# A change to a kernel

A Trainium2 kernel in Tile for eight cores. Each change is traced through the code before it is run; then its result is given, and at the end why.

## The reference

~~~python
import jax, jax.numpy as jnp
from jax import lax
import numpy as np
D_MODEL = 1024
BATCH = 1
SEQ = 512
DEPTH = 1
CHUNK = 64
POOL_WINDOWS = (2, 4, 8, 16)
POOL_GROUPS = len(POOL_WINDOWS)
D_POOL = D_MODEL // 2
POOL_GC = D_POOL // POOL_GROUPS
RWKV_HEAD = 64
D_RWKV = D_MODEL
RWKV_HEADS = D_RWKV // RWKV_HEAD
D_DECAY_LORA = 64
D_AAA_LORA = 64
D_GATE_LORA = 160
D_FF = 4 * D_MODEL
N_BRANCH = 2
D_SHIFTED = 3 * D_RWKV + D_DECAY_LORA + D_AAA_LORA + D_GATE_LORA
D_IN = D_POOL + D_SHIFTED + N_BRANCH * D_MODEL
SHIFT_SPLITS = (D_RWKV, 2 * D_RWKV, 3 * D_RWKV, 3 * D_RWKV + D_DECAY_LORA,
                3 * D_RWKV + D_DECAY_LORA + D_AAA_LORA)
ALPHA = (2 * DEPTH) ** 0.25
BETA = (8 * DEPTH) ** -0.25
LN_EPS = 1e-5
GN_EPS = 64e-5
kernel_name = "hybrid_pool_rwkv7_adaln_deepnorm"
def layer_norm(x, g, b, eps):
    xf = x.astype(jnp.float32)
    mu = jnp.mean(xf, axis=-1, keepdims=True)
    var = jnp.mean(jnp.square(xf - mu), axis=-1, keepdims=True)
    return (xf - mu) * lax.rsqrt(var + eps) * g.astype(jnp.float32) + b.astype(jnp.float32)
def token_shift(p):
    return jnp.pad(p, ((0, 0), (1, 0), (0, 0)))[:, :-1]
def multiscale_pool(u):
    b, s, _ = u.shape
    ug = u.astype(jnp.float32).reshape(b, s, POOL_GROUPS, POOL_GC)
    cs = jnp.cumsum(ug, axis=1)
    count = jnp.arange(1, s + 1, dtype=jnp.float32)
    outs = []
    for gi, w in enumerate(POOL_WINDOWS):
        cg = cs[:, :, gi]
        lag = jnp.pad(cg[:, : s - w], ((0, 0), (w, 0), (0, 0)))
        cnt = jnp.minimum(count, float(w))
        outs.append((cg - lag) / cnt[None, :, None] - ug[:, :, gi])
    return jnp.stack(outs, axis=2)
def pool_branch(u, pool_mix, pool_scale, w_up):
    b, s, _ = u.shape
    m = multiscale_pool(u)
    m = jnp.einsum('bsgc,gcd->bsgd', m, pool_mix.astype(jnp.float32)).reshape(b, s, D_POOL)
    m = (m * pool_scale.astype(jnp.float32)).astype(u.dtype)
    return m @ w_up
def wkv7_scan(r, decay, k, v, kk, a):
    b, s, h, n = r.shape
    def to_chunks(z):
        return jnp.moveaxis(z, 1, 0).reshape(s // CHUNK, CHUNK, b, h, n)
    seqs = tuple(to_chunks(z) for z in (r, decay, k, v, -kk, kk * a))
    def step(state, inp):
        r_t, w_t, k_t, v_t, a_t, b_t = inp
        sa = jnp.einsum('bhvk,bhk->bhv', state, a_t)
        state = (state * w_t[:, :, None, :] + sa[..., None] * b_t[:, :, None, :]
                 + v_t[..., None] * k_t[:, :, None, :])
        return state, jnp.einsum('bhvk,bhk->bhv', state, r_t)
    def chunk_step(state, chunk_inp):
        return lax.scan(step, state, chunk_inp)
    state0 = jnp.zeros((b, h, n, n), jnp.float32)
    _, out = lax.scan(chunk_step, state0, seqs)
    return jnp.moveaxis(out.reshape(s, b, h, n), 0, 1)
def rwkv7_branch(ps, mu, w0, w_decay_up, a0, w_aaa_up, w_gate_up, k_k, k_a, r_k, gn_g, gn_b, w_up):
    b, s, _ = ps.shape
    xs = ps + (token_shift(ps) - ps) * mu
    r, k, v, xw, xa, xg = jnp.split(xs, SHIFT_SPLITS, axis=-1)
    w = -jax.nn.softplus(-(w0 + jnp.tanh(xw) @ w_decay_up)) - 0.5
    decay = jnp.exp(-jnp.exp(w.astype(jnp.float32)))
    a = jax.nn.sigmoid(a0 + xa @ w_aaa_up)
    g = jax.nn.sigmoid(xg) @ w_gate_up
    def heads(z):
        return z.astype(jnp.float32).reshape(b, s, RWKV_HEADS, RWKV_HEAD)
    kk = heads(k * k_k)
    kk = kk / jnp.maximum(jnp.linalg.norm(kk, axis=-1, keepdims=True), 1e-12)
    k = k * (1 + (a - 1) * k_a)
    rh, kh, vh = heads(r), heads(k), heads(v)
    o = wkv7_scan(rh, heads(decay), kh, vh, kk, heads(a))
    o = layer_norm(o, gn_g.reshape(RWKV_HEADS, RWKV_HEAD), gn_b.reshape(RWKV_HEADS, RWKV_HEAD), GN_EPS)
    o = o + jnp.sum(rh * kh * r_k.astype(jnp.float32), axis=-1, keepdims=True) * vh
    o = (o.reshape(b, s, D_RWKV) * g.astype(jnp.float32)).astype(ps.dtype)
    return o @ w_up
def setup_float32(seed: int = 0) -> dict:
    key = jax.random.key(0)
    ks = jax.random.split(key, 28)
    L = DEPTH
    def nrm(k, shape, scale):
        return jax.random.normal(k, shape, jnp.float32) * scale
    return {
        "x": nrm(ks[0], (BATCH, SEQ, D_MODEL), 1.0),
        "c": nrm(ks[1], (BATCH, D_MODEL), 1.0),
        "w_ada": nrm(ks[2], (L, D_MODEL, 6 * D_MODEL), 0.5 * D_MODEL ** -0.5),
        "b_ada": nrm(ks[3], (L, 6 * D_MODEL), 0.02),
        "w_in": nrm(ks[4], (L, D_MODEL, D_IN), D_MODEL ** -0.5),
        "mu_shift": jax.random.uniform(ks[5], (L, D_SHIFTED), jnp.float32),
        "pool_mix": nrm(ks[6], (L, POOL_GROUPS, POOL_GC, POOL_GC), POOL_GC ** -0.5),
        "pool_scale": 1.0 + nrm(ks[7], (L, D_POOL), 0.1),
        "w_pool_up": nrm(ks[8], (L, D_POOL, D_MODEL), D_POOL ** -0.5),
        "w0": jax.random.uniform(ks[9], (L, D_RWKV), jnp.float32, -4.0, 1.0),
        "w_decay_up": nrm(ks[10], (L, D_DECAY_LORA, D_RWKV), 0.5 * D_DECAY_LORA ** -0.5),
        "a0": nrm(ks[11], (L, D_RWKV), 0.5),
        "w_aaa_up": nrm(ks[12], (L, D_AAA_LORA, D_RWKV), 0.5 * D_AAA_LORA ** -0.5),
        "w_gate_up": nrm(ks[13], (L, D_GATE_LORA, D_RWKV), D_GATE_LORA ** -0.5),
        "k_k": 0.85 + nrm(ks[14], (L, D_RWKV), 0.05),
        "k_a": 1.0 + nrm(ks[15], (L, D_RWKV), 0.05),
        "r_k": nrm(ks[16], (L, RWKV_HEADS, RWKV_HEAD), 0.1),
        "gn_g": 1.0 + nrm(ks[17], (L, D_RWKV), 0.05),
        "gn_b": nrm(ks[18], (L, D_RWKV), 0.02),
        "w_rwkv_up": nrm(ks[19], (L, D_RWKV, D_MODEL), D_RWKV ** -0.5),
        "w_out": nrm(ks[20], (L, D_MODEL, D_MODEL), BETA * D_MODEL ** -0.5),
        "ln1_g": 1.0 + nrm(ks[21], (L, D_MODEL), 0.05),
        "ln1_b": nrm(ks[22], (L, D_MODEL), 0.02),
        "w_ff1": nrm(ks[23], (L, D_MODEL, D_FF), D_MODEL ** -0.5),
        "w_ff2": nrm(ks[24], (L, D_FF, D_MODEL), BETA * D_FF ** -0.5),
        "ln2_g": 1.0 + nrm(ks[25], (L, D_MODEL), 0.05),
        "ln2_b": nrm(ks[26], (L, D_MODEL), 0.02),
    }
def reference_float32(x, c, w_ada, b_ada, w_in, mu_shift, pool_mix, pool_scale, w_pool_up, w0, w_decay_up,
              a0, w_aaa_up, w_gate_up, k_k, k_a, r_k, gn_g, gn_b, w_rwkv_up, w_out, ln1_g, ln1_b,
              w_ff1, w_ff2, ln2_g, ln2_b):
    cond = jax.nn.silu(c)
    for l in range(DEPTH):
        mod = (cond @ w_ada[l] + b_ada[l])[:, None, :]
        sh1, sc1, gt1, sh2, sc2, gt2 = jnp.split(mod, 6, axis=-1)
        h = x * (1 + sc1) + sh1
        p = h @ w_in[l]
        p_pool, p_rwkv, p_gate = jnp.split(p, (D_POOL, D_POOL + D_SHIFTED), axis=-1)
        y_pool = pool_branch(p_pool, pool_mix[l], pool_scale[l], w_pool_up[l])
        y_rwkv = rwkv7_branch(p_rwkv, mu_shift[l], w0[l], w_decay_up[l], a0[l], w_aaa_up[l],
                              w_gate_up[l], k_k[l], k_a[l], r_k[l], gn_g[l], gn_b[l], w_rwkv_up[l])
        g_pool, g_rwkv = jnp.split(jax.nn.sigmoid(p_gate), 2, axis=-1)
        mixed = (g_pool * y_pool + g_rwkv * y_rwkv) @ w_out[l]
        x = layer_norm(ALPHA * x + (1 + gt1) * mixed, ln1_g[l], ln1_b[l], LN_EPS).astype(x.dtype)
        h = x * (1 + sc2) + sh2
        f = jnp.square(jax.nn.relu(h @ w_ff1[l])) @ w_ff2[l]
        x = layer_norm(ALPHA * x + (1 + gt2) * f, ln2_g[l], ln2_b[l], LN_EPS).astype(x.dtype)
    return x
_drawn_inputs = setup_float32
def setup_float32(seed=0):
    import zlib
    import numpy as np
    out = dict(_drawn_inputs(seed))
    spreads = {}
    factors = {'w_decay_up': 5.059,
     'k_k': 8.0,
     'k_a': 5.424,
     'gn_g': 7.825,
     'gn_b': 28.394,
     'ln1_b': 2.713,
     'ln2_b': 2.806,
     'pool_scale': 3.348}
    for name, (base, spread) in spreads.items():
        noise = np.random.default_rng([zlib.crc32(name.encode()), seed]).standard_normal(out[name].shape)
        drawn = base * np.exp(spread * noise) if base else spread * noise
        out[name] = __import__('jax').numpy.asarray(drawn.astype(out[name].dtype))
    for name, factor in factors.items():
        out[name] = (out[name] * factor).astype(out[name].dtype)
    return out
def setup_inputs():
    return {k: jnp.asarray(v).astype(jnp.bfloat16) for k, v in setup_float32(0).items()}
def reference(**inputs):
    out = reference_float32(**{k: v.astype(jnp.float32) for k, v in inputs.items()})
    return jax.tree.map(lambda v: v.astype(jnp.bfloat16), out)
~~~

## The kernel

This version passes the check below. Parts that the changes do not touch are left out, as marked.

~~~python
import math
import numpy as np
import concourse.bass as bass
import concourse.tile as tile
from concourse import mybir
AF = mybir.ActivationFunctionType
ALU = mybir.AluOpType
BF = mybir.dt.bfloat16
F32 = mybir.dt.float32
AX = ("core_a", "core_b", "hbm")
GROUPS = [list(range(8))]
ALPHA = 2.0 ** 0.25
LN_EPS = 1e-5
GN_EPS = 64e-5
E05 = math.exp(-0.5)
NBIAS = 8
def input_shard_spec():
    return {
        "c": (None, AX),
        "w_ada": (None, AX, None),
        "w0": (None, AX), "a0": (None, AX), "k_k": (None, AX), "k_a": (None, AX),
        "r_k": (None, AX, None), "gn_g": (None, AX), "gn_b": (None, AX),
        "w_decay_up": (None, None, AX), "w_aaa_up": (None, None, AX), "w_gate_up": (None, None, AX),
        "w_ff1": (None, None, AX), "w_ff2": (None, AX, None),
    }
def _consts():
    i = np.arange(128)
    same_head = (i[:, None] // 64) == (i[None, :] // 64)
    ident = np.eye(128)
    ones_h = same_head.astype(np.float64)
    cen = ident - same_head / 64.0
    j64 = same_head / 64.0
    p = (i % 64)[:, None]
    f = np.arange(64)[None, :]
    blk = lambda n: (p // n) == (f // n)
    low = (f < p)
    up = (p < f)
    upi = (p <= f)
    d_ = low & blk(16)
    dT = up & blk(16)
    e1T = up & blk(32) & ~blk(16)
    e2T = up & ~blk(32)
    id2 = (p == f)
    cols = [ones_h, cen, j64, np.ones((128, 128)) / 1024.0]
    cols += [m.astype(np.float64) for m in (d_, dT, e1T, e2T, up, upi, id2)]
    return ident, np.concatenate(cols, axis=1)
def kernel(tc, ins, outs):
    nc = tc.nc
    import ml_dtypes
    bf16 = ml_dtypes.bfloat16
    ident_np, cb_np = _consts()
    t_ident = nc.inline_tensor(ident_np.astype(bf16), name="c_ident")
    t_cb = nc.inline_tensor(cb_np.astype(bf16), name="c_cb")
    sm = np.ones((128, 8, 64), np.float32)
    sm[:, :, 0] = 0.0
    inv = np.zeros((8, 4, 64), np.float32)
# ... lines 57 to 63 stand in the diff
        cnt = [0]
        stack = ExitStack()
        cur = [stack.enter_context(tc.sbuf_pool(name="phase_a", bufs=1))]
        def sb(shape, dt=BF, tag=None, bufs=1):
            cnt[0] += 1
            if tag:
                return cur[0].tile(shape, dt, name=f"t{cnt[0]}", tag=tag, bufs=bufs)
            return cur[0].tile(shape, dt, name=f"t{cnt[0]}")
        def kp(shape, dt=BF):
            cnt[0] += 1
            return keep.tile(shape, dt, name=f"k{cnt[0]}")
        def ps(shape, dt=F32):
            cnt[0] += 1
            return pp.tile(shape, dt, name=f"p{cnt[0]}", tag="ps", bufs=8)
        def const(val):
            t = kp([128, 1], F32)
            P_.memset(t[:], val)
            return t
        pid_s = SY.partition_id()
        pid_v = V.partition_id()
        def after(d, *gates):
            for g in gates:
                if g is not None:
                    tc.add_manual_dep(d.ins, g.ins.name, mybir.DependencyInfo(mybir.DependencyClass.Sync, mybir.DependencyReason.DATA), reason="load order")
            return d
# ... lines 89 to 149 stand in the diff
                d = after(SY.dma_start(**kw), gate, hist[-2])
                hist.append(d)
            for s in range(2):
                ld(out=wgt[:, s], in_=dcols(3872 + s * 1024))
            ld(out=wada2[:, 0:2048], in_=ins["w_ada"][0][:, 2048:4096])
            ld(out=wada2[:, 2048:4096], in_=ins["w_ada"][0][:, 4096:6144])
# ... lines 156 to 163 stand in the diff
                for h in range(4):
                    ld(out=w[:, h * 2:h * 2 + 2], in_=ins[nm][0][h * 256:(h + 1) * 256].rearrange("(k p) c -> p k c", p=128))
            for h in range(2):
                ld(out=wf1[:, h * 4:h * 4 + 4], in_=ins["w_ff1"][0][h * 512:(h + 1) * 512].rearrange("(k p) c -> p k c", p=128))
            for h in range(2):
                ld(out=wf2[:, h * 2:h * 2 + 2], in_=ins["w_ff2"][0][h * 256:(h + 1) * 256].rearrange("(k p) c -> p k c", p=128))
        ones_h, cen, j64, onesm = (cb[:, i * 128:(i + 1) * 128] for i in range(4))
        mD, mDT, mE1T, mE2T, mUP, mUPI, mID = (cb[:, 512 + i * 64:512 + (i + 1) * 64] for i in range(7))
        bc8 = lambda m: m.unsqueeze(1).to_broadcast([128, 8, 64])
        c05 = const(0.5)
        c_lneps = const(LN_EPS)
        c_gneps = const(GN_EPS)
        c_nb = const(1e-28 * 2.0 ** 30)
        c_15 = const(15.0 * math.log(2.0))
        smask = sb([128, 8, 64], F32)
        P_.memset(smask[:], 1.0)
        P_.memset(smask[:, :, 0:1], 0.0)
        def gather(dst, src, pattern, rearr=False):
            with tc.collective(replica_groups=GROUPS, shared_outs=[dst], sems=1) as cc:
                (r,) = cc.sems
                if rearr:
                    inc = cc.remote_dma_broadcast_einops(dst, src, remote_sem=r, rearrange=pattern)
# ... lines 186 to 195 stand in the diff
            p = ps([128, 512])
            for j in range(n):
                T_.matmul(p[:, j:j + 1], lhsT=w[:, j * 128:(j + 1) * 128], rhs=cond[:], start=True, stop=True)
            part = sb([128, n], F32)
            g = V.tensor_copy(part[:], p[:, 0:n])
            if n == 16:
                loads1(g)
            allp = sb([128, 8, n], F32)
            gather(allp[:], part[:], "R p f -> S p R f")
            tot = sb([128, n], F32)
            V.tensor_reduce(out=tot[:], in_=allp[:].rearrange("p r j -> p j r"), axis=mybir.AxisListType.X, op=ALU.add)
            return tot
        mod1 = modpart(wada, 16)
        ptr = ps([128, 128], BF)
        T_.transpose(ptr[:], prow[:], ident[:])
        pc = kp([128, 128], F32)
        V.tensor_copy(pc[:], ptr[:])
        col = lambda i: pc[:, i:i + 1]
        bada = lambda s: pc[:, 49 + 8 * s:49 + 8 * s + 8]
        sh1 = sb([128, 8], F32)
# ... lines 216 to 263 stand in the diff
        loa4 = loa[:].rearrange("p r (m t) -> p r m t", m=3)
# ... lines 265 to 271 stand in the diff
            t = sb([128, 513], F32, tag="f513", bufs=3)
            P_.memset(t[:, 0:1], 0.0)
            S_.activation(t[:, 1:513], p[:], AF.Copy, scale=col(i))
            o = sb([128, 512], dt)
            V.scalar_tensor_tensor(out=o[:], in0=p[:], scalar=omu[:, i:i + 1], in1=t[:, 0:512], op0=ALU.mult, op1=ALU.add)
            return o
        k0 = shifted(wk, 1)
        ksq = sb([128, 512])
        S_.activation(ksq[:], k0[:], AF.Square, scale=col(5))
        v0 = shifted(wv, 2)
        r0 = shifted(wr, 0)
        pz = ps([128, 512])
# ... lines 284 to 321 stand in the diff
        V.tensor_tensor(out=kkn[:], in0=kk[:], in1=rim[:], op=ALU.mult)
# ... lines 323 to 329 stand in the diff
        V.tensor_tensor(out=kt[:], in0=k2[:], in1=E3[:], op=ALU.mult)
        rt = sb([128, 512])
        V.tensor_tensor(out=rt[:], in0=r0[:], in1=E1[:], op=ALU.mult)
        HS = (slice(0, 64), slice(64, 128))
        cs = lambda c: slice(c * 64, c * 64 + 64)
        def pairs(terms, dt=F32):
            p = ps([128, 8, 64], dt)
            for c in range(8):
                for h in range(2):
                    for i, (l, r) in enumerate(terms):
                        T_.matmul(p[HS[h], c, :], lhsT=l(h, c), rhs=r(h, c), start=i == 0, stop=i == len(terms) - 1)
            return p
        ch_ = lambda t: (lambda h, c: t[HS[h], cs(c)])
        tm = lambda t: (lambda h, c: t[HS[h], c, :])
        idm = lambda h, c: ident[HS[h], HS[h]]
        def masked(p, m):
            o = sb([128, 8, 64])
            V.tensor_tensor(out=o[:], in0=p[:], in1=bc8(m), op=ALU.mult)
            return o
        def evac(p, eng, rot=True):
            o = sb([128, 8, 64], tag="ev", bufs=8) if rot else sb([128, 8, 64])
            if eng is S_:
                S_.copy(o[:], p[:])
            else:
                V.tensor_copy(o[:], p[:])
            return o
        abT = pairs([(ch_(bt), ch_(at))])
        DT = masked(abT, mDT)
        ab = pairs([(ch_(at), ch_(bt))])
        D = masked(ab, mD)
        E1T = masked(abT, mE1T)
        E2T = masked(abT, mE2T)
        FT = sb([128, 8, 64])
        P_.tensor_tensor(out=FT[:], in0=DT[:], in1=bc8(mID), op=ALU.add)
        akT = masked(pairs([(ch_(kt), ch_(at))]), mUP)
        def trans(src):
            p = ps([128, 8, 64], BF)
            for c in range(8):
                for h in range(2):
                    T_.transpose(p[HS[h], c, :], src[HS[h], cs(c)], ident[HS[h], HS[h]])
# ... lines 370 to 390 left out
        X2 = evac(pairs([(tm(E2T), tm(N2))]), V)
        MT = evac(pairs([(idm, tm(N2T)), (tm(X2), tm(N2T))]), V)
        rbT = masked(pairs([(ch_(bt), ch_(rt))]), mUPI)
        rkT = masked(pairs([(ch_(kt), ch_(rt))]), mUPI)
        WU = sb([128, 8, 128])
        for hf in range(2):
            p = ps([128, 4, 128])
            for c4 in range(4):
                c = hf * 4 + c4
                for h in range(2):
                    T_.matmul(p[HS[h], c4, :], lhsT=MT[HS[h], c, :], rhs=Z[HS[h], c, :], start=True, stop=True)
            if hf:
                S_.copy(WU[:, 4:8, :], p[:])
            else:
                V.tensor_copy(WU[:, 0:4, :], p[:])
        W1 = lambda h, c: WU[HS[h], c, 0:64]
        U0 = lambda h, c: WU[HS[h], c, 64:128]
        Gm = evac(pairs([(idm, idm), (W1, tm(btt))]), V, False)
        pH = pairs([(tm(btt), U0), (tm(ktt), tm(vt))])
        Hh = sb([128, 8, 64], F32)
        V.tensor_tensor(out=Hh[:], in0=pH[:], in1=PT[:].to_broadcast([128, 8, 64]), op=ALU.mult)
        QT = evac(pairs([(idm, ch_(rt)), (W1, tm(rbT))]), S_, False)
        Sst = sb([128, 8, 64])
        V.tensor_copy(Sst[:, 1, :], Hh[:, 0, :])
        po = ps([128, 8, 64])
        pch = ps([128, 8, 64])
        for c in range(8):
            if 1 <= c < 7:
                for h in range(2):
                    T_.matmul(pch[HS[h], c, :], lhsT=Gm[HS[h], c, :], rhs=Sst[HS[h], c, :], start=True, stop=True)
                V.scalar_tensor_tensor(out=Sst[:, c + 1, :], in0=pch[:, c, :], scalar=PT[:, c, :], in1=Hh[:, c, :], op0=ALU.mult, op1=ALU.add)
            for h in range(2):
                T_.matmul(po[HS[h], c, :], lhsT=U0(h, c), rhs=rbT[HS[h], c, :], start=True, stop=False)
# ... lines 424 to 436 stand in the diff
        T_.matmul(pb[:], lhsT=rkm[:], rhs=rk[:], start=True, stop=True)
# ... lines 438 to 444 stand in the diff
        T_.matmul(pc_o[:], lhsT=cen, rhs=osb[:], start=True, stop=True)
        osq = sb([128, 512])
        S_.square(osq[:], pc_o[:])
        pvar = ps([128, 512])
        T_.matmul(pvar[:], lhsT=j64, rhs=osq[:], start=True, stop=True)
# ... lines 450 to 456 stand in the diff
        V.tensor_tensor(out=y2[:], in0=pc_o[:], in1=y1[:], op=ALU.mult)
        of = kp([128, 8, 64])
        V.tensor_tensor(out=of[:].rearrange("p a b -> p (a b)"), in0=y2[:], in1=bb[:], op=ALU.add)
        oa = kp([128, 8, 64])
        gsd = sb([128, 8, 2, 64])
        for s in range(2):
            p = proj(wgt[:, s])
            V.tensor_copy(gsd[:, :, s, :], p[:].rearrange("p (a b) -> p a b", b=64))
        gal = kp([128, 8, 128])
        gather(gal[:], gsd[:].rearrange("p a s t -> p a (s t)"), "R p S f -> S p R f", rearr=True)
        ppo = ps([128, 4, 80])
        for g in range(4):
            for k in range(8):
                T_.matmul(ppo[:, g, :], lhsT=wpool[:, k, g * 128:(g + 1) * 128], rhs=hown[:, k, :], start=k == 0, stop=k == 7)
        u = sb([128, 4, 80], F32)
        S_.copy(u[:], ppo[:])
        s2 = sb([128, 4, 80], F32)
        P_.tensor_tensor(out=s2[:, :, 1:80], in0=u[:, :, 1:80], in1=u[:, :, 0:79], op=ALU.add)
        s4 = sb([128, 4, 80], F32)
        P_.tensor_tensor(out=s4[:, 1:4, 3:80], in0=s2[:, 1:4, 3:80], in1=s2[:, 1:4, 1:78], op=ALU.add)
        s8 = sb([128, 4, 80], F32)
        P_.tensor_tensor(out=s8[:, 2:4, 7:80], in0=s4[:, 2:4, 7:80], in1=s4[:, 2:4, 3:76], op=ALU.add)
        s16 = sb([128, 4, 80], F32)
        P_.tensor_tensor(out=s16[:, 3, 15:80], in0=s8[:, 3, 15:80], in1=s8[:, 3, 7:72], op=ALU.add)
        ms = sb([128, 4, 64], F32)
        for g, t in enumerate((s2, s4, s8, s16)):
            P_.tensor_tensor(out=ms[:, g, :], in0=t[:, g, 16:80], in1=invc[:, g, :], op=ALU.mult)
        mm = sb([128, 4, 64])
        P_.tensor_tensor(out=mm[:], in0=ms[:], in1=u[:, :, 16:80], op=ALU.subtract)
        pmx = ps([128, 4, 64])
        for g in range(4):
# ... lines 488 to 502 stand in the diff
        mb2 = kp([128, 32], F32)
        V.tensor_tensor(out=mb2[:], in0=mod2[:], in1=pc[:, 65:97], op=ALU.add)
        g1p = kp([128, 32], F32)
        V.tensor_scalar(out=g1p[:], in0=mb2[:], scalar1=1.0, scalar2=None, op0=ALU.add)
        gt1 = g1p[:, 0:8]
        sh2 = mb2[:, 8:16]
# ... lines 509 to 524 stand in the diff
        cur[0] = stack.enter_context(tc.sbuf_pool(name="phase_b", bufs=1, reuse_waits="tile"))
        pyr = ps([128, 8, 64])
        for b in range(8):
            for r in range(8):
                T_.matmul(pyr[:, b, :], lhsT=wru[:, r, b * 128:(b + 1) * 128], rhs=oa[:, r, :], start=r == 0, stop=r == 7)
        yr = sb([128, 8, 64])
        V.tensor_tensor(out=yr[:], in0=pyr[:], in1=sg[:, :, 1, :], op=ALU.mult)
        mi = sb([128, 8, 64])
        V.tensor_tensor(out=mi[:], in0=yr[:], in1=yp[:], op=ALU.add)
        pmo = ps([128, 8, 64])
        for b in range(8):
            for r in range(8):
                T_.matmul(pmo[:, b, :], lhsT=wout[:, r, b * 128:(b + 1) * 128], rhs=mi[:, r, :], start=r == 0, stop=r == 7)
        bcf = lambda a: a.unsqueeze(2).to_broadcast([128, 8, 64])
        bcs = lambda a: a.unsqueeze(1).to_broadcast([128, 8, 64])
        def resid_norm(pin, gate, res):
            t1 = sb([128, 8, 64], F32)
            V.tensor_tensor(out=t1[:], in0=pin[:], in1=bcf(gate), op=ALU.mult)
            xb = sb([128, 8, 64])
            V.tensor_tensor(out=xb[:], in0=t1[:], in1=res[:], op=ALU.add)
            sq = sb([128, 8, 64])
            S_.square(sq[:], xb[:])
            pst = ps([128, 2, 64])
            for b in range(8):
                T_.matmul(pst[:, 0, :], lhsT=onesm, rhs=xb[:, b, :], start=b == 0, stop=b == 7)
            for b in range(8):
                T_.matmul(pst[:, 1, :], lhsT=onesm, rhs=sq[:, b, :], start=b == 0, stop=b == 7)
            mu = sb([128, 64])
            V.tensor_copy(mu[:], pst[:, 0, :])
            m2 = sb([128, 64], F32)
            V.tensor_tensor(out=m2[:], in0=pst[:, 0, :], in1=mu[:], op=ALU.mult)
            var = sb([128, 64], F32)
            V.tensor_tensor(out=var[:], in0=pst[:, 1, :], in1=m2[:], op=ALU.subtract)
            lv = sb([128, 64], F32)
            S_.activation(lv[:], var[:], AF.Ln, bias=c_lneps[:])
            rs = sb([128, 64])
            S_.activation(rs[:], lv[:], AF.Exp, scale=-0.5)
            xc = sb([128, 8, 64])
            V.tensor_tensor(out=xc[:], in0=xb[:], in1=bcs(mu[:]), op=ALU.subtract)
            xn = sb([128, 8, 64])
            V.tensor_tensor(out=xn[:], in0=xc[:], in1=bcs(rs[:]), op=ALU.mult)
            return xn
        def affine(xn, a, b, dt=BF):
            t = sb([128, 8, 64])
            V.tensor_tensor(out=t[:], in0=xn[:], in1=bcf(a), op=ALU.mult)
            o = sb([128, 8, 64], dt)
            V.tensor_tensor(out=o[:], in0=t[:], in1=bcf(b), op=ALU.add)
            return o
        xn1 = resid_norm(pmo, gt1, xo)
        h2 = affine(xn1, A2[:], B2b[:])
# ... lines 575 to 581 stand in the diff
        for m in range(4):
            p = ps([128, 512])
            for k in range(8):
                T_.matmul(p[:], lhsT=wf1[:, k, m * 128:(m + 1) * 128], rhs=h2a4[:, :, k, :], start=k == 0, stop=k == 7)
            rl = sb([128, 512])
            S_.activation(rl[:], p[:], AF.Relu)
            V.tensor_tensor(out=hf1[:, m, :], in0=rl[:], in1=rl[:], op=ALU.mult)
        fs = sb([128, 8, 8, 64])
        for b in range(8):
            p = ps([128, 512])
            for m in range(4):
                T_.matmul(p[:], lhsT=wf2[:, m, b * 128:(b + 1) * 128], rhs=hf1[:, m, :], start=m == 0, stop=m == 3)
            if b % 2:
                S_.copy(fs[:, :, b, :], p[:].rearrange("p (a t) -> p a t", t=64))
            else:
                V.tensor_copy(fs[:, :, b, :], p[:].rearrange("p (a t) -> p a t", t=64))
        fr = sb([128, 8, 512])
        gather(fr[:], fs[:].rearrange("p s b t -> p s (b t)"), "R p S f -> S p R f", rearr=True)
        pf = ps([128, 8, 64])
# ... lines 601 to 607 stand in the diff
        yt = sb([64, 1024])
        V.tensor_copy(yt[:, 0:512], pyo[:, 0:512])
        S_.copy(yt[:, 512:1024], pyo[:, 512:1024])
        ya = sb([64, 8, 1024])
        gather(ya[:], yt[:], "R p f -> S p R f")
        SY.dma_start(out=outs[0][0].rearrange("(r p) c -> p r c", p=64), in_=ya[:])
        stack.close()
~~~

## The check

Each version is built for the chip and then run in the instruction-level simulator with its race detector on. The run must end, and the outputs must be finite and agree with the reference within bounds. A version can fail by a data race, a semaphore race, a deadlock, NaN or inf, wrong values, a read of memory that it has not written, or a refusal by the build. The simulator fills memory that was never written with NaN and refuses most reads of bytes that still belong to an earlier tile. Tile gives a tile its slot at its first write; tiles of one tag take their slots in the order in which the code first writes them, while other ready work may be reordered; a deadlock over slots is found when the kernel is built. The race detector takes semaphore waits and drains, with what follows from them, as order. Queue order serves between TensorE's matmuls and transposes, except in the row-tile case below; on another engine it does not order a compute instruction's write after an earlier compute instruction's read, whatever the distance. It also counts as data races, when nothing orders them, two engines on one PSUM bank and 32-partition quadrant, reads included; two matmuls from different row tiles of one tiling mode into one bank and quadrant; and two Pool instructions in which different Q7 cores both read or both write the same 16 partitions, the cores being counted from each operand's start partition. A wait on an engine's compute instruction covers its earlier compute instructions. Most reads of SBUF or PSUM bytes last written under another tensor's name are refused, padding included.

## Change 1, to the kernel above

~~~diff
--- before.py
+++ after.py
@@ -57,7 +57,8 @@
     for r in range(8):
         for g, w in enumerate((2, 4, 8, 16)):
             inv[r, g] = 1.0 / np.minimum(np.arange(64) + r * 64 + 1, w)
-    t_inv = nc.inline_tensor(inv.reshape(8, 256), name="c_inv")
+    inv = np.concatenate([inv.reshape(8, 256), (np.arange(8) > 0).astype(np.float32)[:, None]], axis=1)
+    t_inv = nc.inline_tensor(inv, name="c_inv")
     V, S_, P_, T_, SY = nc.vector, nc.scalar, nc.gpsimd, nc.tensor, nc.sync
     from contextlib import ExitStack
     with tc.sbuf_pool(name="keep", bufs=1) as keep, tc.psum_pool(name="ps", bufs=1) as pp:
@@ -89,61 +90,71 @@
         cT = sb([128, 1])
         SY.dma_start(out=cT[:], in_=ins["c"][0].rearrange("(p o) -> p o", o=1))
         wada = sb([128, 2048])
-        SY.dma_start(out=wada[:], in_=ins["w_ada"][0][:, 0:2048])
+        S_.dma_start(out=wada[:], in_=ins["w_ada"][0][:, 0:2048])
         ident = kp([128, 128])
         S_.dma_start(out=ident[:], in_=t_ident[:, :])
+        prow = sb([128, 128])
+        prow2 = sb([128, 128])
+        P_.memset(prow[:], 0.0)
+        P_.memset(prow2[:], 0.0)
+        v1 = lambda n, k: ins[n][0].rearrange("(a c) -> a c", a=k)
+        x_own = sb([64, 1024])
+        SY.dma_start(out=x_own[:], in_=ins["x"][0][bass.ds(pid_s * 64, 64), :])
+        x_halo = sb([16, 1024])
+        SY.dma_start(out=x_halo[:], in_=ins["x"][0][bass.ds((pid_s * 64 + 496) % 512, 16), :])
         x_sb = sb([128, 4, 1024], tag="xw")
-        for a in range(4):
-            (S_ if a % 2 == 0 else SY).dma_start(out=x_sb[:, a], in_=ins["x"][0][a * 128:(a + 1) * 128])
-        prow = sb([128, 128])
-        P_.memset(prow[:], 0.0)
-        v1 = lambda n, k: ins[n][0].rearrange("(a c) -> a c", a=k)
+        xr = ins["x"][0].rearrange("(a p) c -> p a c", p=128)
+        SY.dma_start(out=x_sb[:, 0:2], in_=xr[:, 0:2])
+        SY.dma_start(out=x_sb[:, 2:4], in_=xr[:, 2:4])
         P_.dma_start(out=prow[49:97, :], in_=v1("b_ada", 48))
         P_.dma_start(out=prow[10:12, :], in_=ins["mu_shift"][0][3072:3328].rearrange("(a c) -> a c", a=2))
         P_.dma_start(out=prow[12:13, 0:32], in_=ins["mu_shift"][0:1, 3328:3360])
-        for s in range(3):
-            SY.dma_start(out=prow[s:s + 1, :], in_=ins["mu_shift"][0:1, bass.ds(pid_s * 128 + s * 1024, 128)])
-        for row, nm in ((3, "w0"), (4, "a0"), (5, "k_k"), (6, "k_a"), (8, "gn_g"), (9, "gn_b")):
-            S_.dma_start(out=prow[row:row + 1, :], in_=v1(nm, 1))
-        P_.dma_start(out=prow[7:8, :], in_=ins["r_k"].rearrange("o h n -> o (h n)"))
-        P_.dma_start(out=prow[13:17, :], in_=v1("pool_scale", 4))
-        P_.dma_start(out=prow[17:25, :], in_=v1("ln1_g", 8))
-        P_.dma_start(out=prow[25:33, :], in_=v1("ln1_b", 8))
-        P_.dma_start(out=prow[33:41, :], in_=v1("ln2_g", 8))
-        P_.dma_start(out=prow[41:49, :], in_=v1("ln2_b", 8))
+        for row, nm in ((3, "w0"), (4, "a0"), (5, "k_k"), (6, "k_a")):
+            P_.dma_start(out=prow[row:row + 1, :], in_=v1(nm, 1))
+        mu3 = ins["mu_shift"][0][0:3072].rearrange("(s c) -> s c", s=3)
+        SY.dma_start(out=prow[0:3, :], in_=mu3[:, bass.ds(pid_s * 128, 128)])
         win = ins["w_in"][0]
         wcols = lambda st, n: win[:, st:st + n].rearrange("(k p) c -> p k c", p=128)
         dcols = lambda st: win[:, bass.ds(pid_s * 128 + st, 128)].rearrange("(k p) c -> p k c", p=128)
-        wlo = sb([128, 8, 288])
+        wlo = sb([128, 8, 384])
+        P_.memset(wlo[:, :, 288:384], 0.0)
         wk = sb([128, 8, 128])
         wda = sb([128, 128])
         wr = sb([128, 8, 128])
         wv = sb([128, 8, 128])
         cb = kp([128, 512 + 7 * 64])
         wg = sb([128, 2, 128])
-        invc = sb([128, 4, 64], F32)
+        invc_ = sb([128, 257], F32)
+        invc = invc_[:, 0:256].rearrange("p (a b) -> p a b", a=4)
+        hm = invc_[:, 256:257]
         wgt = sb([128, 2, 8, 128])
         wpool = sb([128, 8, 512])
         pmix = sb([128, 4, 128])
         wpu = sb([128, 4, 1024])
-        x_own = sb([64, 1024])
         wada2 = sb([128, 4096], tag="xw")
         wru = kp([128, 8, 1024])
         wout = kp([128, 8, 1024])
         wf1 = kp([128, 8, 512])
         wf2 = kp([128, 4, 1024])
+        SY.dma_start(out=invc_[:], in_=t_inv[bass.ds(pid_s, 1), :].to_broadcast([128, 257]))
+        SY.dma_start(out=cb[:], in_=t_cb[:, :])
         def loads1(gate):
             def ld(**kw):
                 return after(SY.dma_start(**kw), gate)
-            ld(out=wlo[:], in_=wcols(3584, 288))
+            ld(out=wlo[:, :, 0:288], in_=wcols(3584, 288))
             ld(out=wk[:], in_=dcols(512 + 1024))
-            ld(out=cb[:], in_=t_cb[:, :])
             ld(out=wda[0:64, :], in_=ins["w_decay_up"][0])
             ld(out=wda[64:128, :], in_=ins["w_aaa_up"][0])
             ld(out=wv[:], in_=dcols(512 + 2048))
             ld(out=wr[:], in_=dcols(512))
             ld(out=wg[:, 0, :], in_=ins["w_gate_up"][0][0:128])
             ld(out=wg[0:32, 1, :], in_=ins["w_gate_up"][0][128:160])
+            for row, nm in ((8, "gn_g"), (9, "gn_b")):
+                ld(out=prow2[row:row + 1, :], in_=v1(nm, 1))
+            ld(out=prow2[7:8, :], in_=ins["r_k"].rearrange("o h n -> o (h n)"))
+            ld(out=prow2[13:17, :], in_=v1("pool_scale", 4))
+            for row, nm in ((17, "ln1_g"), (25, "ln1_b"), (33, "ln2_g"), (41, "ln2_b")):
+                ld(out=prow2[row:row + 8, :], in_=v1(nm, 8))
         def loads2(gate):
             hist = [None, None]
             def ld(**kw):
@@ -156,8 +167,6 @@
             for h in range(2):
                 ld(out=wpool[:, h * 4:h * 4 + 4], in_=win[h * 512:(h + 1) * 512, 0:512].rearrange("(k p) c -> p k c", p=128))
             ld(out=pmix[:], in_=ins["pool_mix"][0].rearrange("g c d -> c g d"))
-            ld(out=invc[:].rearrange("p a b -> p (a b)"), in_=t_inv[bass.ds(pid_s, 1), :].to_broadcast([128, 256]))
-            ld(out=x_own[:], in_=ins["x"][0][bass.ds(pid_s * 64, 64), :])
             for h in range(2):
                 ld(out=wpu[:, h * 2:h * 2 + 2], in_=ins["w_pool_up"][0][h * 256:(h + 1) * 256].rearrange("(k p) c -> p k c", p=128))
             for w, nm in ((wru, "w_rwkv_up"), (wout, "w_out")):
@@ -186,10 +195,9 @@
                 else:
                     inc = cc.remote_dma_broadcast_einops(dst, src, remote_sem=r, repeat=pattern)
                 cc.wait_inc(r, inc, acquire=[dst])
-        ct = sb([128, 1], F32)
-        S_.activation(ct[:], cT[:], AF.Tanh, scale=0.5)
+        S_.preload_act_table_set("sigmoid_and_others")
         ch = sb([128, 1], F32)
-        V.tensor_scalar(out=ch[:], in0=ct[:], scalar1=0.5, scalar2=0.5, op0=ALU.mult, op1=ALU.add)
+        S_.activation(ch[:], cT[:], AF.Sigmoid)
         cond = sb([128, 1])
         V.tensor_tensor(out=cond[:], in0=ch[:], in1=cT[:], op=ALU.mult)
         def modpart(w, n):
@@ -216,48 +224,56 @@
         V.tensor_tensor(out=sh1[:], in0=mod1[:, 0:8], in1=bada(0), op=ALU.add)
         sc1 = sb([128, 8], F32)
         V.scalar_tensor_tensor(out=sc1[:], in0=mod1[:, 8:16], scalar=1.0, in1=bada(1), op0=ALU.add, op1=ALU.add)
-        hT = sb([128, 8, 528])
-        P_.memset(hT[:, :, 0:16], 0.0)
+        pxo = ps([128, 8, 64], BF)
+        pxh = ps([128, 8, 16], BF)
+        for b in range(8):
+            T_.transpose(pxo[:, b, :], x_own[:, b * 128:(b + 1) * 128], ident[0:64, 0:64])
+            T_.transpose(pxh[:, b, :], x_halo[:, b * 128:(b + 1) * 128], ident[0:16, 0:16])
+        hown = sb([128, 8, 80])
+        hh = sb([128, 8, 16])
+        bc16 = lambda a: a.unsqueeze(2).to_broadcast([128, 8, 16])
+        V.tensor_tensor(out=hh[:], in0=pxh[:], in1=bc16(sc1[:]), op=ALU.mult)
+        V.tensor_tensor(out=hh[:], in0=hh[:], in1=bc16(sh1[:]), op=ALU.add)
+        for b in range(8):
+            if b < 3:
+                S_.activation(hown[:, b, 16:80], pxo[:, b, :], AF.Identity, bias=sh1[:, b:b + 1], scale=sc1[:, b:b + 1])
+            else:
+                V.tensor_scalar(out=hown[:, b, 16:80], in0=pxo[:, b, :], scalar1=sc1[:, b:b + 1], scalar2=sh1[:, b:b + 1], op0=ALU.mult, op1=ALU.add)
+        V.tensor_scalar(out=hown[:, :, 0:16], in0=hh[:], scalar1=hm, scalar2=None, op0=ALU.mult)
+        xo = kp([128, 8, 64])
+        S_.activation(xo[:], pxo[:], AF.Copy, scale=ALPHA)
+        hT = sb([128, 8, 512])
         for pr in range(4):
             pt = ps([128, 2, 512], BF)
-            for q in range(2):
-                cbk = pr * 2 + q
-                for a in range(4):
+            for a in range(4):
+                for q in range(2):
+                    cbk = pr * 2 + q
                     T_.transpose(pt[:, q, a * 128:(a + 1) * 128], x_sb[:, a, cbk * 128:(cbk + 1) * 128], ident[:])
             for q in range(2):
                 cbk = pr * 2 + q
-                if q == 0:
-                    S_.activation(hT[:, cbk, 16:528], pt[:, q, :], AF.Identity, bias=sh1[:, cbk:cbk + 1], scale=sc1[:, cbk:cbk + 1])
+                if cbk in (1, 4, 7):
+                    S_.activation(hT[:, cbk, :], pt[:, q, :], AF.Identity, bias=sh1[:, cbk:cbk + 1], scale=sc1[:, cbk:cbk + 1])
                 else:
-                    V.tensor_scalar(out=hT[:, cbk, 16:528], in0=pt[:, q, :], scalar1=sc1[:, cbk:cbk + 1], scalar2=sh1[:, cbk:cbk + 1], op0=ALU.mult, op1=ALU.add)
-        hown = sb([128, 8, 80])
-        V.tensor_copy(hown[:], hT[:, :, bass.ds(pid_v * 64, 80)])
+                    V.tensor_scalar(out=hT[:, cbk, :], in0=pt[:, q, :], scalar1=sc1[:, cbk:cbk + 1], scalar2=sh1[:, cbk:cbk + 1], op0=ALU.mult, op1=ALU.add)
         omu = sb([128, 16], F32)
         V.tensor_scalar(out=omu[:], in0=pc[:, 0:16], scalar1=-1.0, scalar2=1.0, op0=ALU.mult, op1=ALU.add)
-        hw0 = sb([128, 2], F32)
-        V.tensor_scalar(out=hw0[:], in0=pc[:, 3:5], scalar1=0.5, scalar2=None, op0=ALU.mult)
-        hka = sb([128, 1], F32)
-        V.tensor_scalar(out=hka[:], in0=col(6), scalar1=0.5, scalar2=None, op0=ALU.mult)
+        nkk = sb([128, 1], F32)
+        V.tensor_scalar(out=nkk[:], in0=col(5), scalar1=-1.0, scalar2=None, op0=ALU.mult)
         oka = sb([128, 1], F32)
-        V.tensor_scalar(out=oka[:], in0=col(6), scalar1=-0.5, scalar2=1.0, op0=ALU.mult, op1=ALU.add)
-        rkm = sb([128, 128])
-        V.tensor_scalar(out=rkm[:], in0=ones_h, scalar1=col(7), scalar2=None, op0=ALU.mult)
+        V.tensor_scalar(out=oka[:], in0=col(6), scalar1=-1.0, scalar2=1.0, op0=ALU.mult, op1=ALU.add)
         pl = ps([128, 3, 80])
-        for m, (st, n) in enumerate(((0, 128), (128, 128), (256, 32))):
+        for m in range(3):
             for k in range(8):
-                T_.matmul(pl[0:n, m, :], lhsT=wlo[:, k, st:st + n], rhs=hown[:, k, :], start=k == 0, stop=k == 7)
+                T_.matmul(pl[:, m, :], lhsT=wlo[:, k, m * 128:(m + 1) * 128], rhs=hown[:, k, :], start=k == 0, stop=k == 7)
         lo = sb([128, 3, 64])
-        P_.memset(lo[:, 2, :], 0.0)
         lt = sb([128, 3, 64], F32)
-        lx = sb([128, 3, 64], F32)
-        for m, n in enumerate((128, 128, 32)):
-            S_.activation(lt[0:n, m, :], pl[0:n, m, 15:79], AF.Copy, scale=pc[0:n, 10 + m:11 + m])
-            V.scalar_tensor_tensor(out=lx[0:n, m, :], in0=pl[0:n, m, 16:80], scalar=omu[0:n, 10 + m:11 + m], in1=lt[0:n, m, :], op0=ALU.mult, op1=ALU.add)
+        lx = sb([128, 3, 64])
+        for m in range(3):
+            S_.activation(lt[:, m, :], pl[:, m, 15:79], AF.Copy, scale=col(10 + m))
+            V.scalar_tensor_tensor(out=lx[:, m, :], in0=pl[:, m, 16:80], scalar=omu[:, 10 + m:11 + m], in1=lt[:, m, :], op0=ALU.mult, op1=ALU.add)
         S_.activation(lo[0:64, 0, :], lx[0:64, 0, :], AF.Tanh)
         V.tensor_copy(lo[64:128, 0, :], lx[64:128, 0, :])
-        for m, n in ((1, 128), (2, 32)):
-            S_.activation(lt[0:n, m, :], lx[0:n, m, :], AF.Tanh, scale=0.5)
-            g_lo = V.tensor_scalar(out=lo[0:n, m, :], in0=lt[0:n, m, :], scalar1=0.5, scalar2=0.5, op0=ALU.mult, op1=ALU.add)
+        g_lo = S_.activation(lo[:, 1:3, :], lx[:, 1:3, :], AF.Sigmoid)
         loads2(g_lo)
         loa = sb([128, 8, 192])
         gather(loa[:], lo[:].rearrange("p a b -> p (a b)"), "R p f -> S p R f")
@@ -265,7 +281,7 @@
         def proj(w):
             p = ps([128, 512])
             for k in range(8):
-                T_.matmul(p[:], lhsT=w[:, k, :], rhs=hT[:, k, 16:528], start=k == 0, stop=k == 7)
+                T_.matmul(p[:], lhsT=w[:, k, :], rhs=hT[:, k, :], start=k == 0, stop=k == 7)
             return p
         def shifted(w, i, dt=BF):
             p = proj(w)
@@ -284,38 +300,36 @@
         T_.matmul(pz[:], lhsT=wda[0:64, :], rhs=loa4[0:64, :, 0, :], start=True, stop=True)
         pa = ps([128, 512])
         T_.matmul(pa[:], lhsT=wda[64:128, :], rhs=loa4[64:128, :, 0, :], start=True, stop=True)
-        tz = sb([128, 513], F32, tag="f513", bufs=3)[:, 0:512]
-        S_.activation(tz, pz[:], AF.Tanh, bias=hw0[:, 0:1], scale=0.5)
-        ta = sb([128, 512])
-        S_.activation(ta[:], pa[:], AF.Tanh, bias=hw0[:, 1:2], scale=0.5)
-        ld = sb([128, 513], F32, tag="f513", bufs=3)[:, 0:512]
-        V.tensor_scalar(out=ld, in0=tz, scalar1=-0.5 * E05, scalar2=-0.5 * E05, op0=ALU.mult, op1=ALU.add)
+        sgz = sb([128, 513], F32, tag="f513", bufs=3)[:, 0:512]
+        S_.activation(sgz, pz[:], AF.Sigmoid, bias=col(3))
+        sa = sb([128, 512])
+        S_.activation(sa[:], pa[:], AF.Sigmoid, bias=col(4))
+        tl = tc.keep_in_program_order(S_.preload_act_table_set("natural_log_exp_and_others"))
         L = sb([128, 8, 64], F32)
         Lf = L[:].rearrange("p a b -> p (a b)")
-        V.tensor_tensor_scan(out=Lf, data0=smask[:].rearrange("p a b -> p (a b)"), data1=ld, initial=0.0, op0=ALU.mult, op1=ALU.add)
+        V.tensor_tensor_scan(out=Lf, data0=smask[:].rearrange("p a b -> p (a b)"), data1=sgz, initial=0.0, op0=ALU.mult, op1=ALU.add)
         pn = ps([128, 512])
         T_.matmul(pn[:], lhsT=ones_h, rhs=ksq[:], start=True, stop=True)
         lnn = sb([128, 513], F32, tag="f513", bufs=3)[:, 0:512]
-        S_.activation(lnn, pn[:], AF.Ln, bias=c_nb[:], scale=2.0 ** 30)
-        rinv = sb([128, 512])
-        S_.activation(rinv[:], lnn, AF.Exp, bias=c_15[:], scale=-0.5)
-        E1 = sb([128, 512])
-        S_.activation(E1[:], Lf, AF.Exp)
-        E3 = sb([128, 512])
-        S_.activation(E3[:], Lf, AF.Exp, scale=-1.0)
-        E2 = sb([128, 8, 64])
-        P_.memset(E2[:, :, 0:1], 1.0)
-        S_.activation(E2[:, :, 1:64], L[:, :, 0:63], AF.Exp)
-        PT = sb([128, 8, 1], F32)
-        S_.activation(PT[:], L[:, :, 63:64], AF.Exp)
+        with tc.issue_after(tl.ins):
+            S_.activation(lnn, pn[:], AF.Ln, bias=c_nb[:], scale=2.0 ** 30)
+            rinv = sb([128, 512])
+            S_.activation(rinv[:], lnn, AF.Exp, bias=c_15[:], scale=-0.5)
+            E1 = sb([128, 512])
+            S_.activation(E1[:], Lf, AF.Exp, scale=-E05)
+            E3 = sb([128, 512])
+            S_.activation(E3[:], Lf, AF.Exp, scale=E05)
+            E2 = sb([128, 8, 64])
+            P_.memset(E2[:, :, 0:1], 1.0)
+            S_.activation(E2[:, :, 1:64], L[:, :, 0:63], AF.Exp, scale=-E05)
+            PT = sb([128, 8, 1], F32)
+            S_.activation(PT[:], L[:, :, 63:64], AF.Exp, scale=-E05)
         kk = sb([128, 512])
-        V.tensor_scalar(out=kk[:], in0=k0[:], scalar1=col(5), scalar2=None, op0=ALU.mult)
+        V.tensor_scalar(out=kk[:], in0=k0[:], scalar1=nkk[:], scalar2=None, op0=ALU.mult)
         km = sb([128, 512])
-        V.tensor_scalar(out=km[:], in0=ta[:], scalar1=hka[:], scalar2=oka[:], op0=ALU.mult, op1=ALU.add)
+        V.tensor_scalar(out=km[:], in0=sa[:], scalar1=col(6), scalar2=oka[:], op0=ALU.mult, op1=ALU.add)
         k2 = sb([128, 512])
         V.tensor_tensor(out=k2[:], in0=k0[:], in1=km[:], op=ALU.mult)
-        am = sb([128, 512])
-        V.tensor_scalar(out=am[:], in0=ta[:], scalar1=-0.5, scalar2=-0.5, op0=ALU.mult, op1=ALU.add)
         rim = sb([128, 512])
         V.tensor_scalar(out=rim[:], in0=rinv[:], scalar1=1e12, scalar2=None, op0=ALU.min)
         kkn = sb([128, 512])
@@ -323,7 +337,7 @@
         at = sb([128, 512])
         V.tensor_tensor(out=at[:], in0=kkn[:], in1=E2[:].rearrange("p a b -> p (a b)"), op=ALU.mult)
         b_ = sb([128, 512])
-        V.tensor_tensor(out=b_[:], in0=kkn[:], in1=am[:], op=ALU.mult)
+        V.tensor_tensor(out=b_[:], in0=kkn[:], in1=sa[:], op=ALU.mult)
         bt = sb([128, 512])
         V.tensor_tensor(out=bt[:], in0=b_[:], in1=E3[:], op=ALU.mult)
         kt = sb([128, 512])
@@ -424,13 +438,20 @@
                 T_.matmul(po[HS[h], c, :], lhsT=vt[HS[h], c, :], rhs=rkT[HS[h], c, :], start=False, stop=c == 0)
                 if c:
                     T_.matmul(po[HS[h], c, :], lhsT=Sst[HS[h], c, :], rhs=QT[HS[h], c, :], start=False, stop=True)
+        ptr2 = ps([128, 128], BF)
+        T_.transpose(ptr2[:], prow2[:], ident[:])
+        pc2 = kp([128, 64], F32)
+        V.tensor_copy(pc2[:], ptr2[:, 0:64])
+        col2 = lambda i: pc2[:, i:i + 1]
+        rkm = sb([128, 128])
+        V.tensor_scalar(out=rkm[:], in0=ones_h, scalar1=col2(7), scalar2=None, op0=ALU.mult)
         pg = ps([128, 512])
         T_.matmul(pg[:], lhsT=wg[:, 0, :], rhs=loa4[:, :, 1, :], start=True, stop=False)
         T_.matmul(pg[:], lhsT=wg[0:32, 1, :], rhs=loa4[0:32, :, 2, :], start=False, stop=True)
         gs = sb([128, 512])
         S_.copy(gs[:], pg[:])
         gg = sb([128, 512])
-        V.tensor_scalar(out=gg[:], in0=gs[:], scalar1=col(8), scalar2=None, op0=ALU.mult)
+        V.tensor_scalar(out=gg[:], in0=gs[:], scalar1=col2(8), scalar2=None, op0=ALU.mult)
         rk = sb([128, 512])
         V.tensor_tensor(out=rk[:], in0=r0[:], in1=k2[:], op=ALU.mult)
         pb = ps([128, 512])
@@ -438,7 +459,7 @@
         bv = sb([128, 512])
         V.tensor_tensor(out=bv[:], in0=pb[:], in1=v0[:], op=ALU.mult)
         bb = sb([128, 512])
-        V.scalar_tensor_tensor(out=bb[:], in0=bv[:], scalar=col(9), in1=gs[:], op0=ALU.add, op1=ALU.mult)
+        V.scalar_tensor_tensor(out=bb[:], in0=bv[:], scalar=col2(9), in1=gs[:], op0=ALU.add, op1=ALU.mult)
         osb = sb([128, 512])
         S_.copy(osb[:], po[:].rearrange("p a b -> p (a b)"))
         pc_o = ps([128, 512])
@@ -450,7 +471,7 @@
         lnv = sb([128, 513], F32, tag="f513", bufs=3)[:, 0:512]
         S_.activation(lnv, pvar[:], AF.Ln, bias=c_gneps[:])
         rst = sb([128, 512])
-        S_.activation(rst[:], lnv, AF.Exp, scale=-0.5)
+        g_rst = S_.activation(rst[:], lnv, AF.Exp, scale=-0.5)
         y1 = sb([128, 512])
         V.tensor_tensor(out=y1[:], in0=rst[:], in1=gg[:], op=ALU.mult)
         y2 = sb([128, 512])
@@ -488,15 +509,15 @@
             T_.matmul(pmx[:, g, :], lhsT=pmix[:, g, :], rhs=mm[:, g, :], start=True, stop=True)
         mp = sb([128, 4, 64])
         for g in range(4):
-            V.tensor_scalar(out=mp[:, g, :], in0=pmx[:, g, :], scalar1=col(13 + g), scalar2=None, op0=ALU.mult)
+            V.tensor_scalar(out=mp[:, g, :], in0=pmx[:, g, :], scalar1=col2(13 + g), scalar2=None, op0=ALU.mult)
         pyp = ps([128, 8, 64])
         for b in range(8):
             for g in range(4):
                 T_.matmul(pyp[:, b, :], lhsT=wpu[:, g, b * 128:(b + 1) * 128], rhs=mp[:, g, :], start=g == 0, stop=g == 3)
-        tg = sb([128, 8, 2, 64])
-        S_.activation(tg[:].rearrange("p a s t -> p (a s t)"), gal[:].rearrange("p a f -> p (a f)"), AF.Tanh, scale=0.5)
         sg = kp([128, 8, 2, 64])
-        V.tensor_scalar(out=sg[:].rearrange("p a s t -> p (a s t)"), in0=tg[:].rearrange("p a s t -> p (a s t)"), scalar1=0.5, scalar2=0.5, op0=ALU.mult, op1=ALU.add)
+        with tc.issue_after(g_rst.ins):
+            S_.activation(sg[:].rearrange("p a s t -> p (a s t)"), gal[:].rearrange("p a f -> p (a f)"), AF.Sigmoid)
+        tl2 = tc.keep_in_program_order(S_.preload_act_table_set("natural_log_exp_and_others"))
         yp = kp([128, 8, 64])
         V.tensor_tensor(out=yp[:], in0=pyp[:], in1=sg[:, :, 0, :], op=ALU.mult)
         mod2 = modpart(wada2, 32)
@@ -509,16 +530,11 @@
         sc2 = g1p[:, 16:24]
         gt2 = g1p[:, 24:32]
         A2 = kp([128, 8], F32)
-        V.tensor_tensor(out=A2[:], in0=pc[:, 17:25], in1=sc2, op=ALU.mult)
+        V.tensor_tensor(out=A2[:], in0=pc2[:, 17:25], in1=sc2, op=ALU.mult)
         B2 = kp([128, 8], F32)
-        V.tensor_tensor(out=B2[:], in0=pc[:, 25:33], in1=sc2, op=ALU.mult)
+        V.tensor_tensor(out=B2[:], in0=pc2[:, 25:33], in1=sc2, op=ALU.mult)
         B2b = kp([128, 8], F32)
         V.tensor_tensor(out=B2b[:], in0=B2[:], in1=sh2, op=ALU.add)
-        pxo = ps([128, 8, 64], BF)
-        for b in range(8):
-            T_.transpose(pxo[:, b, :], x_own[:, b * 128:(b + 1) * 128], ident[0:64, 0:64])
-        xo = kp([128, 8, 64], F32)
-        S_.activation(xo[:], pxo[:], AF.Copy, scale=ALPHA)
         gather(oa[:], of[:], "R p S f -> S p R f", rearr=True)
         stack.close()
         stack = ExitStack()
@@ -575,7 +591,7 @@
         h2a = sb([128, 8, 512])
         gather(h2a[:], h2[:].rearrange("p a b -> p (a b)"), "R p f -> S p R f")
         h2a4 = h2a[:].rearrange("p r (k t) -> p r k t", k=8)
-        x1 = affine(xn1, pc[:, 17:25], pc[:, 25:33], F32)
+        x1 = affine(xn1, pc2[:, 17:25], pc2[:, 25:33], F32)
         res2 = sb([128, 8, 64], F32)
         V.tensor_scalar(out=res2[:], in0=x1[:], scalar1=ALPHA, scalar2=None, op0=ALU.mult)
         hf1 = sb([128, 4, 512])
@@ -601,7 +617,7 @@
         for r in range(8):
             T_.matmul(pf[:].rearrange("p a b -> p (a b)"), lhsT=ident[:], rhs=fr[:, r, :], start=r == 0, stop=r == 7)
         xn2 = resid_norm(pf, gt2, res2)
-        yo = affine(xn2, pc[:, 33:41], pc[:, 41:49])
+        yo = affine(xn2, pc2[:, 33:41], pc2[:, 41:49])
         pyo = ps([64, 1024], BF)
         for b in range(8):
             T_.transpose(pyo[:, b * 128:(b + 1) * 128], yo[:, b, :], ident[:])
~~~

### Trace

1. Hunks in order.
 - `t_inv` gains column 256, `(np.arange(8) > 0)`.
 - Loads: `wada` moves to the Scalar queue. New: `prow2`, `x_halo` [16,1024], `wlo` widened to 384 with a memset, `invc_` [128,257] sliced into `invc` and `hm`. Row vectors 7-9 and 13-48 move to `prow2`, inside `loads1`.
 - `cond` uses Sigmoid.
 - `hown` is built from `x_own` and `x_halo` through PSUM tiles `pxo` and `pxh`; `xo` moves up and becomes bf16; `hT` shrinks to 512.
 - LoRA rows cover all 128 partitions; Sigmoid replaces Tanh.
 - The decay path scans `sgz` and puts `E05` in the Exp scales; `ta`, `am`, `ld` go; `nkk` is new; `b_` uses `sa`.
 - `ptr2`/`pc2` are formed after `po`; `col2` replaces `col` for the moved rows.
 - `sg` uses Sigmoid inside an `issue_after`; the late `pxo` block goes; final affines read `pc2`.

2. Does the halo take the right rows? On core 0, `(0 + 496) % 512` gives rows 496..511; on core 1, 560 % 512 = 48 gives rows 48..63; on core 7, 944 % 512 = 432 gives 432..447, just before 448. Core 0 needs zeros: `hm` is column 256, 0.0 for rank 0 and 1.0 otherwise, and `hown[:, :, 0:16]` is `hh * hm`. The old zero columns are reproduced.

3. Who writes `hown`? Columns 16..79 come from the b loop for all 8 blocks, columns 0..15 from the masked halo, so all 80 are written before `pl`. `hh` is written twice on Vector, in place. The Trainium skill says the pipeline drain does not make a same-engine read-after-write safe there; the Tile framework records that dependency and emits the wait.

4. Can `pxo` be read by two engines at once? It is [128,8,64] bf16, 1024 bytes, one bank. Scalar reads b = 0..2, Vector 3..7, then Scalar reads it whole for `xo`. Tile serializes same-bank pairs within a tensor. `pxh` is a separate tile and so another bank. The 1- or 2-byte transposes have unit-step runs of 64 and 16 elements, starting on 4-byte boundaries, so pairs stay aligned as the skill's PSUM page requires.

5. Does any read reach unwritten bytes in the widened LoRA path? `wlo[:, :, 288:384]` is memset, so `pl[:, 2, :]` rows 32..127 are zero. `prow` row 12 beyond column 31 is zero from the memset, giving scale 0 and `omu` 1. `lx` is zero there and `lo` becomes 0.5; only `loa4[0:32, :, 2, :]` is consumed. It closes with finite data.

6. `prow` and `prow2` rows: `prow` keeps 0-6, 10-12 and 49-96; the users `pc[:, 65:97]`, `bada`, `col(0..6)` and `col(10..12)` match. `prow2` has 7, 8, 9, 13-16 and 17-48; `pc2` copies 64 columns and the highest read is 48. The memset precedes the loads by tracked overlap. `mu3` row s at `pid*128` equals the old `s*1024 + pid*128`.

7. PSUM slots, tag "ps", 8 buffers. From `po` = 0: `pch` 1, `ptr2` 2, `pg` 3, `pb` 4, `pc_o` 5, `pvar` 6, the first `wgt` projection 7, the second 8. `po` is drained by `osb`, which precedes `pc_o`. `ppo` is 9; `pch`'s last reader is the state update. No cycle appears. Tag `f513`: three `t` tiles, then `sgz`, `lnn`, `lnv` take their slots in turn, each after the Vector read of an older one.

8. Scalar ordering edges: `tl` follows `sa` in program order, and the Ln/Exp block follows `tl`; `sg` follows `g_rst`, and `tl2` follows `sg`. All edges point forward in program order, so no cycle. The left-out builder internals are not guessed at.

9. Is the decay algebra intact? Reference: exp(w) = sigmoid(z)·e^-0.5, so log decay is `-E05 * sigmoid(z)`. `L` now sums `sgz`, and `E1`, `E2`, `PT` use `scale=-E05`, `E3` uses `E05`. Equal to the old values. `km`: `sa*k_a + 1 - k_a` equals the reference `1 + (a-1)*k_a`.

10. Do the signs of the delta rule survive? Old lines: `kk` = k0·`col(5)`, positive, and `am` = `-0.5*ta - 0.5` = -a. So old `at` = +kk·E2 and old `b_` = `kkn*am` = -kk·a. Their product is -kk·kk·a, matching the reference pair `-kk`, `kk * a`.
 New lines: `nkk` = -`col(5)`, `kk[:]` = `k0 * nkk`, so `kkn` = -kk, since `rim` is positive. Then `at` = `kkn*E2` = -kk·E2, and `b_` = `in0=kkn[:], in1=sa[:]` = -kk·a.
 The negation enters both factors; their product is +kk·kk·a.

11. Could another line compensate? `FT` still adds `DT` to `mID`, `Gm` still adds the identity to W1 times `btt`, and `QT` adds W1 times `rbT`; none changed. `ksq` squares, so its sign is immune. The left-out lines 370 to 390 are untouched and were right for the old pair, in which `b_` was the same -kk·a; only `at` has flipped. Every state correction contains one `at` and one `bt`, so each correcting rank-one term changes sign to first order: the recurrence adds sa·b where it should subtract.

12. How large is that, and does it stay finite? With a near 0.5 and slow channels (`w0` down to -4, decay about 0.99), state persists for tens of tokens in a 64-wide head, so removed components are a sizeable fraction of the state and now get added instead. Growth per step in one direction is at most about 1 + a, against decay, with nearly random keys; overflow is not expected. The group norm rescales, then `gn_g`, near 7.8, makes this branch large in `mixed`.

13. Weighing: the halo and the slots close by steps 2 and 7, and the bank sharing by step 4. The sign flip in step 10 holds on every core and schedule. The forecast is a run that ends with finite outputs off the reference; the leftover doubt is the size of the bound.

Verdict before the run: it gives wrong values (chance of passing: 5 in 100).

### Result

The version gave wrong values.

~~~text
AssertionError: relative error 6.733688e-01 > 2e-2
assert 0.6733688202863335 < 0.02
~~~

## Trying a fix

Step 10 holds: `at` and `b_` both carry the minus of `nkk`, which gives the relative error 6.733688e-01 against the bound 2e-2. The repair must make their signs opposite; negating `at` restores the old signs of both factors and keeps `nkk` and `sa`.

~~~diff
--- before.py
+++ after.py
@@ -336,5 +336,5 @@
         V.tensor_tensor(out=kkn[:], in0=kk[:], in1=rim[:], op=ALU.mult)
         at = sb([128, 512])
-        V.tensor_tensor(out=at[:], in0=kkn[:], in1=E2[:].rearrange("p a b -> p (a b)"), op=ALU.mult)
+        V.scalar_tensor_tensor(out=at[:], in0=kkn[:], scalar=-1.0, in1=E2[:].rearrange("p a b -> p (a b)"), op0=ALU.mult, op1=ALU.mult)
         b_ = sb([128, 512])
         V.tensor_tensor(out=b_[:], in0=kkn[:], in1=sa[:], op=ALU.mult)
~~~

With `kkn` = -kk, `at` becomes +kk·E2 and `b_` stays -kk·a, the signs the left-out lines had in the passing version. The Vector instruction count, tiles, PSUM slots and dependencies are unchanged. An immediate scalar in `scalar_tensor_tensor` is already used for `sc1`. The decay, `km`, halo and row moves agree with the reference on recount, so a second value fault is only a small risk. Chance of passing: 94 in 100.

The patched version passed the check.

The run confirms that giving `at` and `b_` opposite signs is enough for the check; the patched version was not run on a chip. The patch cures the fault and adds no wait. It gives up no part of the change, though `nkk` now negates what the new `scalar=-1.0` in `at` negates back. Putting that -1.0 into `b_` instead, beside `sa`, would mend it in the reference's own signs, which no run tested.

## Why change 1 failed

The deciding rule is the reference's own formula, in the code: the scan is fed `-kk, kk * a`, so the product of the two factors must carry one minus sign. Before the change `am` = -a entered only `b_`, while `kk` was scaled by `col(5)`, which protected the product. A chip would compute the same wrong product, since the flipped sign lies in the program's arithmetic and does not depend on timing.

The trace in hindsight. Step 10 decided it by following the sign of `kkn` into both `at` and `b_`; step 11 rightly found no compensating line in the printed code. Step 11 leaned partly on left-out lines, which the repair leaves untouched.

The result settles the doubt about the size of the error: 0.67 is far over the bound. Step 12's expectation of finite values held too.

The patched version keeps the halo, `prow2`, Sigmoid and preload changes, so those raise no failure in this check.

To carry over. When a minus sign is moved to a shared factor, multiply out every product that uses the factor, and compare the sign of each with the reference: where two users of one negated tile are multiplied together, the sign cancels.
